# A change to a kernel

A Trainium2 kernel in raw Bass. Each change is traced through the code before it is run; then its result is given, and at the end why.

## The inputs

From the reference program:

~~~python
D_MODEL = 1024
BATCH = 1
SEQ = 512
DEPTH = 1
DEC_BATCH = 8
DEC_SEQ = 8
PAST_LEN = 4096
PAGE_SIZE = 128
N_BRANCH = 4
BR_WIDTH = D_MODEL // 2
SGU_GROUPS = 4
SGU_CHUNK = 128
SGU_GDIM = BR_WIDTH // SGU_GROUPS
LRU_HEADS = 4
LRU_HDIM = BR_WIDTH // LRU_HEADS
CONV_W = 4
LRU_C = 8.0
POOL_WINDOWS = (2, 4, 8, 16)
POOL_GROUPS = len(POOL_WINDOWS)
POOL_GDIM = BR_WIDTH // POOL_GROUPS
POOL_BUF = max(POOL_WINDOWS) - 1
HG_HEADS = 4
HG_DK = BR_WIDTH // HG_HEADS
HG_DV = BR_WIDTH // HG_HEADS
HG_CHUNK = 64
N_MEM = 256
X_HEADS = 4
X_HDIM = D_MODEL // X_HEADS
N_EXPERTS = 16
N_GROUPS = 4
EXPERTS_PER_GROUP = N_EXPERTS // N_GROUPS
TOP_K = 2
D_EXPERT = D_MODEL // 2
DN_ALPHA = (2 * DEPTH) ** 0.25
DN_BETA = (8 * DEPTH) ** -0.25
LN_EPS = 1e-5
RMS_EPS = 1e-6
SPLIT_POINTS = tuple(BR_WIDTH * k for k in range(1, 10))
IN_WIDTH = 9 * BR_WIDTH + N_BRANCH * D_MODEL
kernel_name = 'hybrid_gated_sgu_rglru_pool_hgrn2_moe_step'
~~~

The reference program's inputs, by name, type and shape:

~~~text
x_prompt: float32 [1, 512, 1024]
x_sample: float32 [8, 8, 1024]
mem_prompt: float32 [1, 256, 1024]
cache_mem_k: float32 [1, 8, 256, 4, 256]
cache_mem_v: float32 [1, 8, 256, 4, 256]
state_conv: float32 [1, 8, 3, 512]
state_rglru: float32 [1, 8, 512]
state_pool: float32 [1, 8, 15, 512]
state_hgrn: float32 [1, 8, 4, 128, 128]
ln_in_g: float32 [1024]
ln_in_b: float32 [1024]
w_in: float32 [1, 1024, 8704]
b_in: float32 [1, 8704]
sgu_ln_g: float32 [1, 512]
sgu_ln_b: float32 [1, 512]
sgu_w: float32 [1, 4, 128, 128]
sgu_b: float32 [1, 4, 128]
conv_w: float32 [1, 4, 512]
conv_b: float32 [1, 512]
lru_wr: float32 [1, 4, 128, 128]
lru_br: float32 [1, 512]
lru_wi: float32 [1, 4, 128, 128]
lru_bi: float32 [1, 512]
lru_lambda: float32 [1, 512]
pool_w: float32 [1, 4, 128, 128]
pool_b: float32 [1, 512]
pool_scale: float32 [1, 512]
hgrn_lb: float32 [1, 512]
hgrn_norm_g: float32 [1, 128]
w_branch: float32 [1, 4, 512, 1024]
w_out: float32 [1, 1024, 1024]
x_wq: float32 [1, 1024, 1024]
x_wk: float32 [1, 1024, 1024]
x_wv: float32 [1, 1024, 1024]
x_wo: float32 [1, 1024, 1024]
ln_g: float32 [1, 3, 1024]
ln_b: float32 [1, 3, 1024]
router_w: float32 [1024, 16]
router_b: float32 [16]
e_wg: float32 [1, 16, 1024, 512]
e_wu: float32 [1, 16, 1024, 512]
e_wd: float32 [1, 16, 512, 1024]
~~~

## The kernel

This version passes the check below. Parts that the changes do not touch are left out, as marked.

~~~python
from contextlib import ExitStack
import numpy as np
import concourse.bass as bass
from concourse import mybir
F32 = mybir.dt.float32
I32 = mybir.dt.int32
ALU = mybir.AluOpType
ACT = mybir.ActivationFunctionType
AX = mybir.AxisListType.X
D = 1024
W = 512
TP = 512
NSEQ, LSEQ = 8, 8
TS = NSEQ * LSEQ
T = TP + TS
P = 128
KD = D // P
KW = W // P
TILES = [P] * (TP // P) + [TS]
NT = len(TILES)
HALF = T // 2
PP = HALF * 2 - TP
PH = HALF - PP
NMEM, XH, XD = 256, 4, 256
NE, NG, EPG, DE = 16, 4, 4, 512
ALPHA = 2.0 ** 0.25
LN_EPS, RMS_EPS = 1e-5, 1e-6
CONV_W, POOL_BUF = 4, 15
WINDOWS = (2, 4, 8, 16)
LRU_C = 8.0
LEVELS = (64, 32, 16, 8, 4, 2, 1)
SLOT = 2048
ITEMS = TP // P + NSEQ
MOE_T = 24
GU, GV, GY, GX, GC, GQ, GF, GI, GO, GZ = range(10)
PAR_BIN = 0
PAR_CW = 68
PAR_CB = PAR_CW + CONV_W * KW
PAR_BR, PAR_BI, PAR_LAM, PAR_PB, PAR_PS = (PAR_CB + 4 * k for k in range(1, 6))
PAR_NG = PAR_PS + 4
PAR_N = PAR_NG + 1
C_ID, C_ONE, C_TRI, C_STRI, C_MASK = 0, 128, 256, 384, 512
C_RH = C_MASK + 7 * 128
C_RL = C_RH + T
C_BLK = C_RL + T
C_RC = C_BLK + NSEQ
C_N = C_RC + 4 * 16
# ... lines 48 to 72 left out
    def add(name, bank):
        uses[name] = (bank, count[bank])
        count[bank] += 1
    turn = {"low": 0, "high": 0}
    def low(name):
        add(name, turn["low"] % 4)
        turn["low"] += 1
    def high(name):
        add(name, 4 + turn["high"] % 4)
        turn["high"] += 1
# ... lines 83 to 104 left out
    for item in range(ITEMS + 1):
# ... lines 106 to 125 left out
    moe_base = list(count)
    return uses, merge_base, moe_base
def z_units():
    out = [("go", h) for h in range(KW)] + [(g, j) for j in range(KW) for g in ("xb", "c")]
    out += [(g, j) for j in range(KW) for g in ("yg", "u")] + [("v", t) for t in range(NT)]
    return out
# ... lines 132 to 183 left out
    before = len(plan)
# ... lines 185 to 193 left out
RING = 6
MERGE_LAST = (7, 3, 7, 15, 11, 15)
def trunk(nc, x_p, x_s, mem, ck, cv, st_conv, st_h, st_pool, st_hg, ln_in_g, ln_in_b, w_in, b_in, sgu_g, sgu_b_ln,
# ... lines 197 to 199 left out
    uses, merge_base, moe_base = psum_schedule()
    steps = mixer_steps()
    chunks, first_merge, landed_all = weight_plan()
    moe_landed = landed_all + [0] * RING
    chunk = {name: (slot, value) for name, slot, value, _ in chunks}
    x0_d = nc.dram_tensor("x0_scratch", (T, D), F32, kind="Internal").ap()
    x2_d = nc.dram_tensor("x2_scratch", (T, D), F32, kind="Internal").ap()
    tab_d = nc.dram_tensor("token_of_slot", ((MOE_T + 2) * P, 1), I32, kind="Internal").ap()
    ys_d = nc.dram_tensor("expert_rows", (MOE_T * P, D), F32, kind="Internal").ap()
    with ExitStack() as ctx:
        base = 16512
        def place(name, at, shape, dtype=F32):
            size = int(np.prod(shape[1:]))
            assert base + 4 * (at + size) <= 229344, name
            return nc.alloc_sbuf_tensor_at(name, shape, dtype, offset=base + 4 * at, align_bytes=4)
        def sem(name):
            return ctx.enter_context(nc.semaphore(name))
# ... lines 217 to 235 left out
        x_tok = place("x_tok", 42944, [P, NT, D])
# ... lines 237 to 275 left out
        NRING = 12
        mring = place("mring", 0, [P, NRING, SLOT])
        xg = place("xg", 24576, [P, 2, D])
        xgT = place("xgT", 26624, [P, 2, KD, P])
        hs = place("hs", 28672, [P, 2, DE])
        hT = place("hT", 29696, [P, 2, 4, P])
        y_out = place("y_out", 30720, [P, 2, D])
# ... lines 283 to 285 left out
        c2 = place("c2", 42000, [P, C2_N])
        rbias = place("rbias", 42400, [P, NE])
        cols = place("cols", 42424, [P, 12, 20])
        ints = place("ints", 42664, [P, 5, 8], I32)
        eid = place("eid", 42704, [P, MOE_T], I32)
        eidf = place("eidf", 42728, [P, MOE_T])
        table = place("table", 42752, [P, MOE_T + 2], I32)
        zeros_i = place("zeros_i", 42784, [P, MOE_T + 2], I32)
        bank = [ctx.enter_context(nc.psum_tensor(f"bank{b}", [P, 512], F32)) for b in range(8)]
        full = [sem(f"bank{b}_full") for b in range(8)]
        free = [sem(f"bank{b}_free") for b in range(8)]
        passed = sem("loop_wait_passed")
        landed = [sem(f"ring{k}_landed") for k in range(RING)]
        def acquire(eng, name):
            b, n = uses[name]
            if n:
                eng.wait_ge(free[b], n)
            return bank[b], full[b]
        def loop_wait(eng, semaphore, value):
            eng.wait_ge(semaphore, value)
            eng.sem_inc(passed, 1)
        def attention_item(item):
            if item < TP // P:
                return P, P * item, 0, item == 0
            b = item - TP // P
            return LSEQ, TP + LSEQ * b, (1 + b) % 2, True
        def arrived(eng, name):
            b, n = uses[name]
            eng.wait_ge(full[b], n + 1)
            return bank[b], free[b]
        ld_x, ld_rows, ld_cst, ld_par, ld_raw, ld_small, ld_bias = (
# ... lines 317 to 337 left out
        def w1024(w, c):
            return w[0].rearrange("(k p) n -> p k n", p=P)[:, :, 256 * c:256 * c + 256]
        def slot_k8(k):
            return ring[:, k, :].rearrange("p (k n) -> p k n", k=KD)
        def slot_k4(k):
            return ring[:, k, :].rearrange("p (k n) -> p k n", k=KW)
        def xp_prompt(t, j, at):
            return t[:, j, at:at + TP]
        kv_landed, att_max, att_exp, att_prob = ([sem("memory_set0_landed"), sem("memory_set1_landed")], sem("scores_max"),
                                                 sem("scores_exp"), sem("probabilities"))
        x2_stored, rt_landed, rt_logit, rt_chosen, rt_slots, rt_eid = (
            sem("x2_stored"), sem("router_inputs_landed"), sem("router_scores"), sem("experts_chosen"),
            sem("slots_written"), sem("tile_experts"))
        table_step, xg_idx, xg_landed = sem("slot_table"), sem("gather_index"), [sem("rows0_gathered"), sem("rows1_gathered")]
        ys_stored, yab_landed = [sem("expert_rows0_stored"), sem("expert_rows1_stored")], [sem("pair0_gathered"), sem("pair1_gathered")]
        landed_hi = [sem(f"ring{k}_landed") for k in range(RING, 2 * RING)]
        mlanded = landed + landed_hi
        combined = sem("expert_rows_combined")
        PAR_LOADS, RAW_LOADS, SMALL_LOADS = 9, 4 + NSEQ, 3
        block = ctx.enter_context(nc.Block())
        @block.sync
        def _(sp):
            sp.dma_start(mem_tok[:], mem[0].rearrange("(m p) n -> p m n", p=P)).then_inc(mem_landed, 16)
            def slot_free(n):
                if n >= RING:
                    last = chunks[n - RING][3]
                    if last is None:
                        i, k = divmod(n - RING - first_merge, 6)
                        u = MERGE_LAST[k]
                        b = 2 + u % 2
                        sp.wait_ge(full[b], merge_base[b] + 8 * i + u // 2 + 1)
                    else:
                        b, use = uses[last]
                        sp.wait_ge(full[b], use + 1)
            def load(n, parts):
                slot_free(n)
                for dst, src in parts:
                    sp.dma_start(dst, src).then_inc(landed[chunks[n][1]], 16)
            n = 0
            for w in (x_wk, x_wv):
# ... lines 378 to 380 left out
            def columns(g, at, size):
                return win[:, :, g * W + at:g * W + at + size]
            def pair(n, ga, gb, j):
                s = slot_k8(chunks[n][1])
                load(n, [(s[:, :, 0:P], columns(ga, j * P, P)), (s[:, :, P:2 * P], columns(gb, j * P, P))])
# ... lines 386 to 404 left out
            def merge_parts(br, k):
                s = (first_merge + k) % RING
                if k % 3 == 0:
                    src = w_branch[0, bass.ds(br, 1), :, (k // 3) * 512:(k // 3) * 512 + 512]
                    return slot_k4(s), src.rearrange("a (k p) n -> p (a k) n", p=P)
                c = (k // 3) * 2 + k % 3 - 1
                return slot_k8(s), win[:, :, bass.ds(GZ * W + br * D + 256 * c, 256)]
# ... lines 412 to 414 left out
            with sp.Fori(1, 4) as i:
                for k in range(6):
                    u = MERGE_LAST[k]
                    b = 2 + u % 2
                    loop_wait(sp, full[b], i * 8 + (merge_base[b] - 8 + u // 2 + 1))
                    dst, src = merge_parts(3 - i, k)
                    sp.dma_start(dst, src).then_inc(landed[(first_merge + k) % RING], 16)
            n += 18
            for w in (w_out, x_wq, x_wo):
# ... lines 424 to 426 left out
            assert n == len(chunks)
            def expert_parts(e, u, k):
                s = mring[:, 6 * u + k, :]
                if k < 4:
                    w = (e_wg, e_wu)[k // 2][0, bass.ds(e, 1), :, 256 * (k % 2):256 * (k % 2) + 256]
                    return s.rearrange("p (k n) -> p k n", k=KD), w.rearrange("a (k p) n -> p (a k) n", p=P)
                w = e_wd[0, bass.ds(e, 1), :, 512 * (k - 4):512 * (k - 4) + 512]
                return s.rearrange("p (k n) -> p k n", k=KW), w.rearrange("a (k p) n -> p (a k) n", p=P)
            chunk_bank = (0, 0, 1, 1, 5, 6)
            sp.wait_ge(rt_eid, 1)
            for u in range(2):
                e = sp.value_load(eid[0:1, u:u + 1], min_val=0, max_val=NE - 1)
                for k in range(6):
                    if u == 0:
                        b, use = uses[chunks[len(chunks) - RING + (k - len(chunks)) % RING][3]]
                        sp.wait_ge(full[b], use + 1)
                    dst, src = expert_parts(e, u, k)
                    sp.dma_start(dst, src).then_inc(mlanded[6 * u + k], 16)
            with sp.Fori(1, MOE_T // 2) as i:
                for u in range(2):
                    e = sp.value_load(eid[0:1, bass.ds(i * 2 + u, 1)], min_val=0, max_val=NE - 1)
                    for k in range(6):
                        b = chunk_bank[k]
                        loop_wait(sp, full[b], i * 2 + (moe_base[b] + u - 1))
                        dst, src = expert_parts(e, u, k)
                        sp.dma_start(dst, src).then_inc(mlanded[6 * u + k], 16)
        @block.scalar
        def _(act):
            seen = [0]
            def link(ins):
                seen[0] += 1
                ins.then_inc(act_step, 1)
                act.wait_ge(act_step, seen[0])
            def copy_out(name, dst, cols, rows=P):
                ps, fr = arrived(act, name)
                act.activation(dst, ps[0:rows, cols[0]:cols[1]] if len(dst.shape) == 2 else
                               ps[0:rows, cols[0]:cols[1]].rearrange("p (a b) -> p a b", a=dst.shape[1]),
                               ACT.Copy).then_inc(fr, 1)
            act.dma_start(cst[:], cst_in).then_inc(ld_cst, 16)
            copy_out("par", pc[:, 0:PAR_N], (0, PAR_N))
            copy_out("pst", pst[:], (0, 480))
            ps, fr = arrived(act, "cst")
            for j in range(KW):
                dst = xpad[:, j, 3 + TP:].rearrange("p (b t) -> p b t", b=NSEQ)[:, :, 0:3]
                act.activation(dst, ps[:, 24 * j:24 * j + 24].rearrange("p (b t) -> p b t", b=NSEQ), ACT.Copy)
            act.activation(h0[:], ps[:, 96:128].rearrange("p (a b) -> p a b", a=KW), ACT.Copy).then_inc(fr, 1)
            copy_out("sgw", swT[:], (0, 512))
            copy_out("wbd", sbT[0:TS], (0, 256), TS)
            for k in range(4):
                copy_out(f"memT{k}", memT[:, 2 * k:2 * k + 2, :], (0, 512))
            def deviation(n, rows):
                act.wait_ge(ln_var, n + 1)
                o = 16 * (n % 2)
                act.activation(small[0:rows, o + 15:o + 16], small[0:rows, o + 14:o + 15], ACT.Sqrt).then_inc(ln_std, 1)
# ... lines 481 to 553 left out
            def released(eng, name):
                b, n = uses[name]
                eng.wait_ge(free[b], n + 1)
# ... lines 557 to 600 left out
            def layer_out(n_ln, names, dst):
                for t in range(NT):
                    deviation(n_ln + t, TILES[t])
                for t in range(NT):
                    for s in range(2):
                        copy_out(f"{names}{t}{'ab'[s]}", dst[:, 4 * s:4 * s + 4, t * P:t * P + TILES[t]], (0, 4 * TILES[t]))
# ... lines 607 to 630 left out
            for t in range(NT):
                ps, fr = arrived(act, f"rt{t}")
                if t == 0:
                    act.wait_ge(rt_logit, 1)
                act.activation(rsc[0:TILES[t], 0, NE * t:NE * t + NE], ps[0:TILES[t], 0:NE], ACT.Sigmoid).then_inc(fr, 1)
            def turn_rows(n_expr, u):
                loop_wait(act, full[2], n_expr + (moe_base[2] + 1))
                act.activation(xgT[:, u, 0:4, :], bank[2][:, :].rearrange("p (a b) -> p a b", a=4), ACT.Copy).then_inc(free[2], 1)
            act.wait_ge(full[2], moe_base[2] + 1)
            act.activation(xgT[:, 0, 0:4, :], bank[2][:, :].rearrange("p (a b) -> p a b", a=4), ACT.Copy).then_inc(free[2], 1)
            act.sem_inc(ys_stored[0], 16)
            act.sem_inc(ys_stored[1], 16)
            with act.Fori(0, MOE_T // 2) as i:
                for u in range(2):
                    n = i * 2 + u
                    loop_wait(act, full[0], i * 2 + (moe_base[0] + u + 1))
                    act.activation(hs[:, u, :], bank[0][:, :], ACT.Silu).then_inc(free[0], 1)
                    turn_rows(i * 2 + (u + 1), 1 - u)
                    loop_wait(act, full[4], i * 2 + (moe_base[4] + u + 1))
                    act.activation(hT[:, u], bank[4][:, :].rearrange("p (a b) -> p a b", a=4), ACT.Copy).then_inc(free[4], 1)
                    loop_wait(act, full[5], i * 2 + (moe_base[5] + u + 1))
                    loop_wait(act, ys_stored[u], i * 16 + 16)
                    act.activation(y_out[:, u, 0:512], bank[5][:, :], ACT.Copy).then_inc(free[5], 1)
                    loop_wait(act, free[5], i * 2 + (moe_base[5] + u + 1))
                    loop_wait(act, free[6], i * 2 + (moe_base[6] + u + 1))
                    act.dma_start(ys_d[bass.ds(i * (2 * P) + u * P, P), :], y_out[:, u, :]).then_inc(ys_stored[u], 16)
            for t in range(NT):
                deviation(n_ln + 2 * NT + t, TILES[t])
        @block.tensor
        def _(pe):
            ident = cst[:, C_ID:C_ID + P]
            def mm(out, lhsT, rhs, start, stop):
                return pe.matmul(out, lhsT, rhs, start=start, stop=stop)
            def released(name):
                b, n = uses[name]
                pe.wait_ge(free[b], n + 1)
            def arrived_chunk(name):
                slot, value = chunk[name]
                pe.wait_ge(landed[slot], value)
                return slot
# ... lines 671 to 673 left out
            ps, fu = acquire(pe, "par")
            pe.transpose(ps[:, 0:PAR_N], par[0:PAR_N, :], ident[0:PAR_N, 0:PAR_N]).then_inc(fu, 1)
            pe.wait_ge(ld_raw, 16 * RAW_LOADS)
            ps, fu = acquire(pe, "pst")
# ... lines 678 to 712 left out
            def turn_tokens(name, source, t, ready, value):
                pe.wait_ge(ready, value)
                rows = TILES[t]
                for s in range(2):
                    ps, fu = acquire(pe, f"{name}{t}{'ab'[s]}")
                    for e in range(4):
                        c = 4 * s + e
                        m = pe.transpose(ps[:, rows * e:rows * e + rows], source[0:rows, t, P * c:P * c + P],
                                         ident[0:rows, 0:rows])
                    m.then_inc(fu, 1)
# ... lines 723 to 809 left out
            def level(name, sname, left, right):
                ps, fu = acquire(pe, name)
                for c in range(4):
                    m = mm(ps[:, P * c:P * c + P], left[:, P * c:P * c + P], right[:, P * c:P * c + P], True, True)
                m.then_inc(fu, 1)
                if sname:
                    ps, fu = acquire(pe, sname)
                    mm(ps[0:TS, 0:TS], left[:, TP:T], right[:, TP:T], True, True).then_inc(fu, 1)
            def both(weights, x, names):
                ps, fu = acquire(pe, names[0])
                mm(ps[:, :], weights, x[:, 0:TP], True, True).then_inc(fu, 1)
                ps, fu = acquire(pe, names[1])
                mm(ps[:, 0:TS], weights, x[:, TP:T], True, True).then_inc(fu, 1)
# ... lines 823 to 881 left out
            def token_major(name, x, w, t):
                rows = TILES[t]
                for s in range(2):
                    ps, fu = acquire(pe, f"{name}{t}{'ab'[s]}")
                    for c in range(2):
                        slot = arrived_chunk(f"{w}{2 * s + c}")
                        for k in range(KD):
                            m = mm(ps[0:rows, 256 * c:256 * c + 256], x[:, k, P * t:P * t + rows], slot_k8(slot)[:, k, :],
                                   k == 0, k == KD - 1)
                    m.then_inc(fu, 1)
# ... lines 892 to 985 left out
            m.then_inc(fu, 1)
            def turn_gathered(u):
                for s in range(2):
                    for e in range(4):
                        c = 4 * s + e
                        m = pe.transpose(bank[2 + s][:, P * e:P * e + P], xg[:, u, P * c:P * c + P], ident)
                    m.then_inc(full[2 + s], 1)
            pe.wait_ge(xg_landed[0], 16)
            pe.wait_ge(free[2], moe_base[2])
            pe.wait_ge(free[3], moe_base[3])
            turn_gathered(0)
            with pe.Fori(0, MOE_T // 2) as i:
                for u in range(2):
                    loop_wait(pe, free[2], i * 2 + (moe_base[2] + u + 1))
                    loop_wait(pe, free[3], i * 2 + (moe_base[3] + u + 1))
                    for g in range(2):
                        loop_wait(pe, free[g], i * 2 + (moe_base[g] + u))
                        for c in range(2):
                            k6 = 6 * u + 2 * g + c
                            loop_wait(pe, mlanded[k6], i * 16 + (moe_landed[k6] + 16))
                            w = mring[:, k6, :].rearrange("p (k n) -> p k n", k=KD)
                            for k in range(KD):
                                m = mm(bank[g][:, 256 * c:256 * c + 256], xgT[:, u, k, :], w[:, k, :], k == 0, k == KD - 1)
                        m.then_inc(full[g], 1)
                    loop_wait(pe, xg_landed[1 - u], i * 16 + (16 + 16 * u))
                    turn_gathered(1 - u)
                    loop_wait(pe, free[1], i * 2 + (moe_base[1] + u + 1))
                    loop_wait(pe, free[4], i * 2 + (moe_base[4] + u))
                    for e in range(4):
                        m = pe.transpose(bank[4][:, P * e:P * e + P], hs[:, u, P * e:P * e + P], ident)
                    m.then_inc(full[4], 1)
                    loop_wait(pe, free[4], i * 2 + (moe_base[4] + u + 1))
                    for s in range(2):
                        k6 = 6 * u + 4 + s
                        loop_wait(pe, free[5 + s], i * 2 + (moe_base[5 + s] + u))
                        loop_wait(pe, mlanded[k6], i * 16 + (moe_landed[k6] + 16))
                        w = mring[:, k6, :].rearrange("p (k n) -> p k n", k=KW)
                        for k in range(KW):
                            m = mm(bank[5 + s][:, :], hT[:, u, k, :], w[:, k, :], k == 0, k == KW - 1)
                        m.then_inc(full[5 + s], 1)
        @block.vector
        def _(dve):
            seen = [0]
            def link(ins):
                seen[0] += 1
                ins.then_inc(dve_step, 1)
                dve.wait_ge(dve_step, seen[0])
            def released(name):
                b, n = uses[name]
                dve.wait_ge(free[b], n + 1)
            n_ln = [0]
            def norm_stats(x, rows):
                o = 16 * (n_ln[0] % 2)
                size = x.shape[-1]
                pieces = size // 512
                for k in range(pieces):
                    ins = dve.bn_stats(small[0:rows, o + 6 * k:o + 6 * k + 6], x[:, 512 * k:512 * k + 512])
                    link(ins)
                link(dve.bn_aggr(small[0:rows, o + 12:o + 14], small[0:rows, o:o + 6 * pieces]))
                dve.tensor_scalar(small[0:rows, o + 14:o + 15], small[0:rows, o + 13:o + 14], LN_EPS, None,
                                  ALU.add).then_inc(ln_var, 1)
                n_ln[0] += 1
            def norm_apply(n, x, g, b, rows, done):
                o = 16 * (n % 2)
                dve.wait_ge(ln_std, n + 1)
                link(dve.reciprocal(small[0:rows, o + 14:o + 15], small[0:rows, o + 15:o + 16]))
                link(dve.tensor_scalar(x, x, small[0:rows, o + 12:o + 13], small[0:rows, o + 14:o + 15],
                                       ALU.subtract, ALU.mult))
                link(dve.tensor_tensor(x, x, g[0:rows], ALU.mult))
                dve.tensor_tensor(x, x, b[0:rows], ALU.add).then_inc(done, 1)
            def norm_tiles(get, g, b, done, before=None):
                first = n_ln[0]
                for t in range(NT + 1):
                    if t < NT:
                        if before:
                            before(t)
                        norm_stats(get(t), TILES[t])
                    if t:
                        norm_apply(first + t - 1, get(t - 1), g, b, TILES[t - 1], done)
# ... lines 1065 to 1067 left out
            def cview(col, rows, shape):
                return cst[0:rows, col:col + shape[1]].unsqueeze(1).to_broadcast([rows, shape[0], shape[1]])
# ... lines 1070 to 1150 left out
                        def cut(t, side):
                            return t[:, 0:size].rearrange("p (a u c) -> p a u c", u=2, c=step)[:, :, side, :]
# ... lines 1153 to 1180 left out
            LP, LS = POOL_BUF + TP, POOL_BUF + LSEQ
# ... lines 1182 to 1191 left out
                def prompt(t):
                    return t[:, POOL_BUF:LP]
                def samples(t):
                    return t[:, LP:].rearrange("p (b t) -> p b t", b=NSEQ)[:, :, POOL_BUF:]
# ... lines 1196 to 1237 left out
                def cw(k):
                    return pc[:, PAR_CW + KW * k + j:PAR_CW + KW * k + j + 1]
# ... lines 1240 to 1314 left out
            def freed(name, ins):
                b, n = uses[name]
                ins.then_inc(free[b], 1)
                dve.wait_ge(free[b], n + 1)
            def residual(name, t):
                rows = TILES[t]
                for s in range(2):
                    ps, _ = arrived(dve, f"{name}{t}{'ab'[s]}")
                    x = x_tok[0:rows, t, 512 * s:512 * s + 512]
                    freed(f"{name}{t}{'ab'[s]}", dve.scalar_tensor_tensor(x, x, ALPHA, ps[0:rows, :], ALU.mult, ALU.add))
            def tile_of(t):
                return x_tok[0:TILES[t], t, :]
# ... lines 1327 to 1329 left out
            for item in range(ITEMS + 1):
# ... lines 1331 to 1343 left out
                                        ps[:, 0:4 * r].rearrange("p (a c) -> p a c", a=4)).then_inc(fr, 1)
                if item < ITEMS:
                    released(f"S{item}a")
                    released(f"S{item}b")
                    link(dve.reciprocal(m[:, 8:12], m[:, 4:8]))
                    dve.tensor_tensor(p, p, m[:, 8:12].unsqueeze(2).to_broadcast([rows, XH, NMEM]), ALU.mult).then_inc(att_prob, 1)
            released(f"PT{ITEMS - 1}a")
            released(f"PT{ITEMS - 1}b")
            dve.wait_ge(att_prob, ITEMS)
            dve.memset(rsc[:], 0.0).then_inc(rt_logit, 1)
            dve.wait_ge(ld_rows, 144)
            norm_tiles(tile_of, lng, lnb, ln_out, lambda t: residual("att", t))
            for t in range(NT):
# ... lines 1357 to 1361 left out
            def by(a, size):
                return a.rearrange("p (a c) -> p a c", c=size)
            def first_max(v, mx, out, rest, n):
                link(dve.tensor_tensor(arr["equal"][:, 0:4 * n].rearrange("p (a c) -> p a c", c=4), v,
                                       mx.unsqueeze(2).to_broadcast([P, n, 4]), ALU.is_equal))
                eq = arr["equal"][:, 0:4 * n].rearrange("p (a c) -> p a c", c=4)
                dve.tensor_copy(out[:, :, 0], eq[:, :, 0])
                link(dve.tensor_scalar(rest, eq[:, :, 0], -1.0, 1.0, ALU.mult, ALU.add))
                for k in range(1, 4):
                    link(dve.tensor_tensor(out[:, :, k], eq[:, :, k], rest, ALU.mult))
                    if k < 3:
                        link(dve.tensor_tensor(rest, rest, out[:, :, k], ALU.subtract))
# ... lines 1374 to 1384 left out
            dve.tensor_tensor(by(arr["chosen"], EPG), by(arr["chosen"], EPG),
                              col["gbest"].unsqueeze(2).to_broadcast([P, NT * NG, EPG]), ALU.mult).then_inc(rt_chosen, 1)
            dve.wait_ge(rt_chosen, 1)
            link(dve.tensor_tensor(arr["weight"], arr["score"], arr["chosen"], ALU.mult))
# ... lines 1389 to 1405 left out
            link(dve.tensor_scalar(starts, starts, float(P), 1.0, ALU.mult, ALU.add))
            grid = rsc[0:1, 11:17, :].rearrange("p a b -> p (a b)")[:, 0:MOE_T * NE].rearrange("p (a c) -> p a c", c=NE)
            link(dve.tensor_tensor(grid, c2[0:1, C2_TILE:C2_TILE + MOE_T * NE].rearrange("p (a c) -> p a c", c=NE),
                                   ends[0:1].unsqueeze(1).to_broadcast([1, MOE_T, NE]), ALU.is_ge))
            link(dve.tensor_reduce(eidf[0:1, :], grid, AX, ALU.add))
            link(dve.tensor_scalar(eidf[0:1, :], eidf[0:1, :], float(NE - 1), None, ALU.min))
            dve.tensor_copy(eid[0:1, :], eidf[0:1, :]).then_inc(rt_eid, 1)
            ps, fr = arrived(dve, "pos")
            slot = by(arr["slot"], NE)
            for a, z, rows in ((0, NT - 1, P), (NT - 1, NT, TS)):
                ins = dve.tensor_tensor(slot[0:rows, a:z], by(ps[0:rows, 0:NT * NE], NE)[:, a:z],
                                        starts[0:rows].unsqueeze(1).to_broadcast([rows, z - a, NE]), ALU.add)
                if a == 0:
# ... lines 1419 to 1431 left out
            link(dve.tensor_scalar(col["mx"][:, 0:NT], col["mx"][:, 0:NT], -1.0, None, ALU.add))
            dve.tensor_copy(ints[:, 0, 0:NT], col["mx"][:, 0:NT])
            dve.tensor_copy(ints[:, 1, 0:NT], col["sum"][:, 0:NT])
            dve.tensor_copy(ints[:, 2, 0:NT], c2[:, C2_TOK:C2_TOK + NT]).then_inc(rt_slots, 1)
            dve.wait_ge(full[3], moe_base[3] + 1)
            dve.tensor_copy(xgT[:, 0, 4:8, :], bank[3][:, :].rearrange("p (a b) -> p a b", a=4)).then_inc(free[3], 1)
            with dve.Fori(0, MOE_T // 2) as i:
                for u in range(2):
                    loop_wait(dve, full[1], i * 2 + (moe_base[1] + u + 1))
                    loop_wait(dve, free[0], i * 2 + (moe_base[0] + u + 1))
                    dve.tensor_tensor(hs[:, u, :], hs[:, u, :], bank[1][:, :], ALU.mult).then_inc(free[1], 1)
                    loop_wait(dve, full[3], i * 2 + (moe_base[3] + u + 2))
                    dve.tensor_copy(xgT[:, 1 - u, 4:8, :], bank[3][:, :].rearrange("p (a b) -> p a b", a=4)).then_inc(free[3], 1)
                    loop_wait(dve, full[6], i * 2 + (moe_base[6] + u + 1))
                    loop_wait(dve, ys_stored[u], i * 16 + 16)
                    dve.tensor_copy(y_out[:, u, 512:1024], bank[6][:, :]).then_inc(free[6], 1)
            dve.wait_ge(ld_rows, 176)
            def combine(t):
                rows = TILES[t]
                x = tile_of(t)
                link(dve.tensor_scalar(x, x, ALPHA, None, ALU.mult))
                dve.wait_ge(yab_landed[t % 2], 32 * (t // 2 + 1))
                for y, w in ((ya, "wa"), (yb, "wb")):
                    ins = dve.scalar_tensor_tensor(x, y[0:rows, t % 2, :], col[w][0:rows, t:t + 1], x, ALU.mult, ALU.add)
                    if y is ya:
                        link(ins)
                ins.then_inc(combined, 1)
                dve.wait_ge(combined, t + 1)
            norm_tiles(tile_of, lng, lnb, ln_out, combine)
        @block.gpsimd
        def _(pool):
            def rows_of(ap):
                return ap.unsqueeze(0).broadcast_to([P, ap.shape[0]])
            def load_rows(dst, src, s=None):
                pool.dma_start(dst, rows_of(src)).then_inc(s or ld_rows, 16)
            for t in range(4):
                pool.dma_start(x_tok[:, t, :], x_p[0, P * t:P * t + P, :]).then_inc(ld_x, 16)
            pool.dma_start(x_tok[0:TS, 4, :], x_s.rearrange("b t d -> (b t) d")).then_inc(ld_x, 16)
            load_rows(lng[:], ln_in_g)
            load_rows(lnb[:], ln_in_b)
# ... lines 1472 to 1503 left out
            def released(name):
                b, n = uses[name]
                pool.wait_ge(free[b], n + 1)
            def add_bias(buf, rows, name):
                pool.wait_ge(ld_bias, 32)
                for t in range(NT):
                    released(f"{name}{t}_0")
                    v = buf[0:TILES[t], t, :]
                    pool.tensor_tensor(v, v, rows[0:TILES[t]], ALU.add).then_inc(biased, 1)
# ... lines 1513 to 1527 left out
            LP, LS = POOL_BUF + TP, POOL_BUF + LSEQ
# ... lines 1529 to 1554 left out
            for dst, src in outs:
                pool.dma_start(dst, src).then_inc(out_stored, 16)
            pool.wait_ge(sgu_done, KW)
            pool.wait_ge(v_normed, NT + 2)
            for t in range(NT):
                pool.dma_start(x_tok[0:TILES[t], t, :], x0_d[P * t:P * t + TILES[t], :]).then_inc(ld_x, 16)
            load_rows(lng[:], ln_g[0, 0])
            load_rows(lnb[:], ln_b[0, 0])
# ... lines 1563 to 1578 left out
                if item == 4:
                    pool.wait_ge(ln_out, 2 * NT)
                    load_rows(lng[:], ln_g[0, 1])
                    load_rows(lnb[:], ln_b[0, 1])
                pool.dma_start(kv_k[kset][:], ks.rearrange("(m p) h d -> p m (h d)", p=P)).then_inc(kv_landed[kset], 16)
                pool.dma_start(kv_v[kset][:], vs.rearrange("(m p) h d -> p m (h d)", p=P)).then_inc(kv_landed[kset], 16)
            pool.wait_ge(rt_logit, 1)
            pool.dma_start(c2[:], cst2_in).then_inc(rt_landed, 16)
            pool.dma_start(rbias[:], rows_of(rt_b)).then_inc(rt_landed, 16)
            pool.memset(zeros_i[:], 0).then_inc(zeroed, 1)
            pool.wait_ge(zeroed, 5)
            pool.dma_start(tab_d.rearrange("(p c) a -> p (c a)", p=P), zeros_i[:]).then_inc(table_step, 16)
            for t in range(NT):
                pool.wait_ge(ln_out, 2 * NT + t + 1)
                pool.dma_start(x2_d[P * t:P * t + TILES[t], :], x_tok[0:TILES[t], t, :]).then_inc(x2_stored, 16)
            pool.wait_ge(ln_out, 3 * NT)
            load_rows(lng[:], ln_g[0, 2])
# ... lines 1596 to 1598 left out
            for t in range(NT):
                for k in range(2):
                    rows = TILES[t]
                    pool.indirect_dma_start(tab_d, bass.IndirectOffsetOnAxis(ap=ints[0:rows, k, t:t + 1], axis=0),
                                            ints[0:rows, 2, t:t + 1], None).then_inc(table_step, 16)
            pool.wait_ge(table_step, 16 + 16 * 2 * NT)
            pool.dma_start(table[:], tab_d.rearrange("(c p) a -> p (c a)", p=P), allow_slow_non_contiguous=True).then_inc(table_step, 16)
            pool.wait_ge(table_step, 16 + 16 * (2 * NT + 1))
            pool.wait_ge(x2_stored, 16 * NT)
            def gather(index, u):
                return pool.indirect_dma_start(xg[:, u, :], None, x2_d, bass.IndirectOffsetOnAxis(ap=index, axis=0))
            gather(table[:, 0:1], 0).then_inc(xg_landed[0], 16)
            with pool.Fori(0, MOE_T // 2) as i:
                for u in range(2):
                    loop_wait(pool, full[3], i * 2 + (moe_base[3] + u))
                    pool.tensor_copy(ints[:, 3 + u, 0:1], table[:, bass.ds(i * 2 + (u + 1), 1)]).then_inc(xg_idx, 1)
                    loop_wait(pool, xg_idx, i * 2 + (u + 1))
                    gather(ints[:, 3 + u, 0:1], 1 - u).then_inc(xg_landed[1 - u], 16)
            for u in range(2):
                pool.wait_ge(ys_stored[u], 16 + 16 * (MOE_T // 2))
            for t in range(NT):
                rows = TILES[t]
                if t >= 2:
                    pool.wait_ge(combined, t - 1)
                for k, y in enumerate((ya, yb)):
                    pool.indirect_dma_start(y[0:rows, t % 2, :], None, ys_d,
                                            bass.IndirectOffsetOnAxis(ap=ints[0:rows, k, t:t + 1], axis=0)).then_inc(yab_landed[t % 2], 16)
            for t in range(NT):
                pool.wait_ge(ln_out, 3 * NT + t + 1)
                dst = y_p[0, P * t:P * t + P, :] if t < NT - 1 else y_s.rearrange("b t d -> (b t) d")
                pool.dma_start(dst, x_tok[0:TILES[t], t, :]).then_inc(out_stored, 16)
            pool.wait_ge(out_stored, 16 * (7 + NT))
            pool.wait_ge(hg_stored, 32 * KW)
_INS = ["x_prompt", "x_sample", "mem_prompt", "cache_mem_k", "cache_mem_v", "state_conv", "state_rglru", "state_pool",
# ... lines 1633 to 1636 left out
_OUTS = [(1, TP, D), (NSEQ, LSEQ, D), (1, 1, NMEM, XH, XD), (1, 1, NMEM, XH, XD), (1, 1, CONV_W - 1, W), (1, 1, W),
         (1, 1, POOL_BUF, W), (1, 1, KW, P, P), (1, NSEQ, CONV_W - 1, W), (1, NSEQ, W), (1, NSEQ, POOL_BUF, W),
         (1, NSEQ, KW, P, P), (1, NSEQ, LSEQ, W)]
def kernel(**inputs):
# ... lines 1641 to 1648 left out
    for name, a in named:
        arrays[f"in_{name}_dram"] = a
        args.append(nc.dram_tensor(f"in_{name}_dram", a.shape, _mybir.dt.from_np(a.dtype), kind="ExternalInput").ap())
    for i, shape in enumerate(_OUTS):
        args.append(nc.dram_tensor(f"out_{i}_dram", shape, _mybir.dt.float32, kind="ExternalOutput").ap())
# ... lines 1654 to 1657 left out
~~~

## The check

Each version is built for the chip and then run in the instruction-level simulator with its race detector on. The run must end, and the outputs must be finite and agree with the reference within bounds. A version can fail by a data race, a semaphore race, a deadlock, NaN or inf, wrong values, a read of memory that it has not written, or a refusal by the build. The simulator fills memory that was never written with NaN and refuses most reads of bytes that still belong to an earlier tile. The race detector takes semaphore waits and drains, with what follows from them, as order. Queue order serves between TensorE's matmuls and transposes, except in the row-tile case below; on another engine it does not order a compute instruction's write after an earlier compute instruction's read, whatever the distance. It also counts as data races, when nothing orders them, two engines on one PSUM bank and 32-partition quadrant, reads included; two matmuls from different row tiles of one tiling mode into one bank and quadrant; and two Pool instructions in which different Q7 cores both read or both write the same 16 partitions, the cores being counted from each operand's start partition. A wait on an engine's compute instruction covers its earlier compute instructions. Most reads of SBUF or PSUM bytes last written under another tensor's name are refused, padding included.

## Change 1, to the kernel above

~~~diff
--- before.py
+++ after.py
@@ -31,6 +31,7 @@
 LEVELS = (64, 32, 16, 8, 4, 2, 1)
 SLOT = 2048
 ITEMS = TP // P + NSEQ
+MOE_MIN = 2 * T // 128
 MOE_T = 24
 GU, GV, GY, GX, GC, GQ, GF, GI, GO, GZ = range(10)
 PAR_BIN = 0
@@ -289,6 +290,7 @@
         ints = place("ints", 42664, [P, 5, 8], I32)
         eid = place("eid", 42704, [P, MOE_T], I32)
         eidf = place("eidf", 42728, [P, MOE_T])
+        used_tiles = place("used_tiles", 42816, [P, 1], I32)
         table = place("table", 42752, [P, MOE_T + 2], I32)
         zeros_i = place("zeros_i", 42784, [P, MOE_T + 2], I32)
         bank = [ctx.enter_context(nc.psum_tensor(f"bank{b}", [P, 512], F32)) for b in range(8)]
@@ -304,6 +306,9 @@
         def loop_wait(eng, semaphore, value):
             eng.wait_ge(semaphore, value)
             eng.sem_inc(passed, 1)
+        def tiles_used(eng):
+            eng.wait_ge(rt_eid, 1)
+            return eng.value_load(used_tiles[0:1, 0:1], min_val=0, max_val=MOE_T)
         def attention_item(item):
             if item < TP // P:
                 return P, P * item, 0, item == 0
@@ -353,6 +358,7 @@
         landed_hi = [sem(f"ring{k}_landed") for k in range(RING, 2 * RING)]
         mlanded = landed + landed_hi
         combined = sem("expert_rows_combined")
+        rows_filled = sem("unused_tiles_filled")
         PAR_LOADS, RAW_LOADS, SMALL_LOADS = 9, 4 + NSEQ, 3
         block = ctx.enter_context(nc.Block())
         @block.sync
@@ -442,14 +448,16 @@
                         sp.wait_ge(full[b], use + 1)
                     dst, src = expert_parts(e, u, k)
                     sp.dma_start(dst, src).then_inc(mlanded[6 * u + k], 16)
+            used = tiles_used(sp)
             with sp.Fori(1, MOE_T // 2) as i:
                 for u in range(2):
-                    e = sp.value_load(eid[0:1, bass.ds(i * 2 + u, 1)], min_val=0, max_val=NE - 1)
-                    for k in range(6):
-                        b = chunk_bank[k]
-                        loop_wait(sp, full[b], i * 2 + (moe_base[b] + u - 1))
-                        dst, src = expert_parts(e, u, k)
-                        sp.dma_start(dst, src).then_inc(mlanded[6 * u + k], 16)
+                    with sp.If(i * 2 + u < used):
+                        e = sp.value_load(eid[0:1, bass.ds(i * 2 + u, 1)], min_val=0, max_val=NE - 1)
+                        for k in range(6):
+                            b = chunk_bank[k]
+                            loop_wait(sp, full[b], i * 2 + (moe_base[b] + u - 1))
+                            dst, src = expert_parts(e, u, k)
+                            sp.dma_start(dst, src).then_inc(mlanded[6 * u + k], 16)
         @block.scalar
         def _(act):
             seen = [0]
@@ -640,20 +648,24 @@
             act.activation(xgT[:, 0, 0:4, :], bank[2][:, :].rearrange("p (a b) -> p a b", a=4), ACT.Copy).then_inc(free[2], 1)
             act.sem_inc(ys_stored[0], 16)
             act.sem_inc(ys_stored[1], 16)
+            used = tiles_used(act)
             with act.Fori(0, MOE_T // 2) as i:
                 for u in range(2):
-                    n = i * 2 + u
-                    loop_wait(act, full[0], i * 2 + (moe_base[0] + u + 1))
-                    act.activation(hs[:, u, :], bank[0][:, :], ACT.Silu).then_inc(free[0], 1)
-                    turn_rows(i * 2 + (u + 1), 1 - u)
-                    loop_wait(act, full[4], i * 2 + (moe_base[4] + u + 1))
-                    act.activation(hT[:, u], bank[4][:, :].rearrange("p (a b) -> p a b", a=4), ACT.Copy).then_inc(free[4], 1)
-                    loop_wait(act, full[5], i * 2 + (moe_base[5] + u + 1))
-                    loop_wait(act, ys_stored[u], i * 16 + 16)
-                    act.activation(y_out[:, u, 0:512], bank[5][:, :], ACT.Copy).then_inc(free[5], 1)
-                    loop_wait(act, free[5], i * 2 + (moe_base[5] + u + 1))
-                    loop_wait(act, free[6], i * 2 + (moe_base[6] + u + 1))
-                    act.dma_start(ys_d[bass.ds(i * (2 * P) + u * P, P), :], y_out[:, u, :]).then_inc(ys_stored[u], 16)
+                    with act.If(i * 2 + u < used):
+                        n = i * 2 + u
+                        loop_wait(act, full[0], i * 2 + (moe_base[0] + u + 1))
+                        act.activation(hs[:, u, :], bank[0][:, :], ACT.Silu).then_inc(free[0], 1)
+                        turn_rows(i * 2 + (u + 1), 1 - u)
+                        loop_wait(act, full[4], i * 2 + (moe_base[4] + u + 1))
+                        act.activation(hT[:, u], bank[4][:, :].rearrange("p (a b) -> p a b", a=4), ACT.Copy).then_inc(free[4], 1)
+                        loop_wait(act, full[5], i * 2 + (moe_base[5] + u + 1))
+                        loop_wait(act, ys_stored[u], i * 16 + 16)
+                        act.activation(y_out[:, u, 0:512], bank[5][:, :], ACT.Copy).then_inc(free[5], 1)
+                        loop_wait(act, free[5], i * 2 + (moe_base[5] + u + 1))
+                        loop_wait(act, free[6], i * 2 + (moe_base[6] + u + 1))
+                        act.dma_start(ys_d[bass.ds(i * (2 * P) + u * P, P), :], y_out[:, u, :]).then_inc(ys_stored[u], 16)
+                    with act.If(i * 2 + u >= used):
+                        act.sem_inc(ys_stored[u], 16)
             for t in range(NT):
                 deviation(n_ln + 2 * NT + t, TILES[t])
         @block.tensor
@@ -994,35 +1006,37 @@
             pe.wait_ge(free[2], moe_base[2])
             pe.wait_ge(free[3], moe_base[3])
             turn_gathered(0)
+            used = tiles_used(pe)
             with pe.Fori(0, MOE_T // 2) as i:
                 for u in range(2):
-                    loop_wait(pe, free[2], i * 2 + (moe_base[2] + u + 1))
-                    loop_wait(pe, free[3], i * 2 + (moe_base[3] + u + 1))
-                    for g in range(2):
-                        loop_wait(pe, free[g], i * 2 + (moe_base[g] + u))
-                        for c in range(2):
-                            k6 = 6 * u + 2 * g + c
+                    with pe.If(i * 2 + u < used):
+                        loop_wait(pe, free[2], i * 2 + (moe_base[2] + u + 1))
+                        loop_wait(pe, free[3], i * 2 + (moe_base[3] + u + 1))
+                        for g in range(2):
+                            loop_wait(pe, free[g], i * 2 + (moe_base[g] + u))
+                            for c in range(2):
+                                k6 = 6 * u + 2 * g + c
+                                loop_wait(pe, mlanded[k6], i * 16 + (moe_landed[k6] + 16))
+                                w = mring[:, k6, :].rearrange("p (k n) -> p k n", k=KD)
+                                for k in range(KD):
+                                    m = mm(bank[g][:, 256 * c:256 * c + 256], xgT[:, u, k, :], w[:, k, :], k == 0, k == KD - 1)
+                            m.then_inc(full[g], 1)
+                        loop_wait(pe, xg_landed[1 - u], i * 16 + (16 + 16 * u))
+                        turn_gathered(1 - u)
+                        loop_wait(pe, free[1], i * 2 + (moe_base[1] + u + 1))
+                        loop_wait(pe, free[4], i * 2 + (moe_base[4] + u))
+                        for e in range(4):
+                            m = pe.transpose(bank[4][:, P * e:P * e + P], hs[:, u, P * e:P * e + P], ident)
+                        m.then_inc(full[4], 1)
+                        loop_wait(pe, free[4], i * 2 + (moe_base[4] + u + 1))
+                        for s in range(2):
+                            k6 = 6 * u + 4 + s
+                            loop_wait(pe, free[5 + s], i * 2 + (moe_base[5 + s] + u))
                             loop_wait(pe, mlanded[k6], i * 16 + (moe_landed[k6] + 16))
-                            w = mring[:, k6, :].rearrange("p (k n) -> p k n", k=KD)
-                            for k in range(KD):
-                                m = mm(bank[g][:, 256 * c:256 * c + 256], xgT[:, u, k, :], w[:, k, :], k == 0, k == KD - 1)
-                        m.then_inc(full[g], 1)
-                    loop_wait(pe, xg_landed[1 - u], i * 16 + (16 + 16 * u))
-                    turn_gathered(1 - u)
-                    loop_wait(pe, free[1], i * 2 + (moe_base[1] + u + 1))
-                    loop_wait(pe, free[4], i * 2 + (moe_base[4] + u))
-                    for e in range(4):
-                        m = pe.transpose(bank[4][:, P * e:P * e + P], hs[:, u, P * e:P * e + P], ident)
-                    m.then_inc(full[4], 1)
-                    loop_wait(pe, free[4], i * 2 + (moe_base[4] + u + 1))
-                    for s in range(2):
-                        k6 = 6 * u + 4 + s
-                        loop_wait(pe, free[5 + s], i * 2 + (moe_base[5 + s] + u))
-                        loop_wait(pe, mlanded[k6], i * 16 + (moe_landed[k6] + 16))
-                        w = mring[:, k6, :].rearrange("p (k n) -> p k n", k=KW)
-                        for k in range(KW):
-                            m = mm(bank[5 + s][:, :], hT[:, u, k, :], w[:, k, :], k == 0, k == KW - 1)
-                        m.then_inc(full[5 + s], 1)
+                            w = mring[:, k6, :].rearrange("p (k n) -> p k n", k=KW)
+                            for k in range(KW):
+                                m = mm(bank[5 + s][:, :], hT[:, u, k, :], w[:, k, :], k == 0, k == KW - 1)
+                            m.then_inc(full[5 + s], 1)
         @block.vector
         def _(dve):
             seen = [0]
@@ -1347,6 +1361,7 @@
                     released(f"S{item}b")
                     link(dve.reciprocal(m[:, 8:12], m[:, 4:8]))
                     dve.tensor_tensor(p, p, m[:, 8:12].unsqueeze(2).to_broadcast([rows, XH, NMEM]), ALU.mult).then_inc(att_prob, 1)
+            dve.wait_ge(rows_filled, 16)
             released(f"PT{ITEMS - 1}a")
             released(f"PT{ITEMS - 1}b")
             dve.wait_ge(att_prob, ITEMS)
@@ -1409,6 +1424,7 @@
                                    ends[0:1].unsqueeze(1).to_broadcast([1, MOE_T, NE]), ALU.is_ge))
             link(dve.tensor_reduce(eidf[0:1, :], grid, AX, ALU.add))
             link(dve.tensor_scalar(eidf[0:1, :], eidf[0:1, :], float(NE - 1), None, ALU.min))
+            dve.tensor_copy(used_tiles[0:1, :], ends[0:1, NE - 1:NE])
             dve.tensor_copy(eid[0:1, :], eidf[0:1, :]).then_inc(rt_eid, 1)
             ps, fr = arrived(dve, "pos")
             slot = by(arr["slot"], NE)
@@ -1435,16 +1451,18 @@
             dve.tensor_copy(ints[:, 2, 0:NT], c2[:, C2_TOK:C2_TOK + NT]).then_inc(rt_slots, 1)
             dve.wait_ge(full[3], moe_base[3] + 1)
             dve.tensor_copy(xgT[:, 0, 4:8, :], bank[3][:, :].rearrange("p (a b) -> p a b", a=4)).then_inc(free[3], 1)
+            used = tiles_used(dve)
             with dve.Fori(0, MOE_T // 2) as i:
                 for u in range(2):
-                    loop_wait(dve, full[1], i * 2 + (moe_base[1] + u + 1))
-                    loop_wait(dve, free[0], i * 2 + (moe_base[0] + u + 1))
-                    dve.tensor_tensor(hs[:, u, :], hs[:, u, :], bank[1][:, :], ALU.mult).then_inc(free[1], 1)
-                    loop_wait(dve, full[3], i * 2 + (moe_base[3] + u + 2))
-                    dve.tensor_copy(xgT[:, 1 - u, 4:8, :], bank[3][:, :].rearrange("p (a b) -> p a b", a=4)).then_inc(free[3], 1)
-                    loop_wait(dve, full[6], i * 2 + (moe_base[6] + u + 1))
-                    loop_wait(dve, ys_stored[u], i * 16 + 16)
-                    dve.tensor_copy(y_out[:, u, 512:1024], bank[6][:, :]).then_inc(free[6], 1)
+                    with dve.If(i * 2 + u < used):
+                        loop_wait(dve, full[1], i * 2 + (moe_base[1] + u + 1))
+                        loop_wait(dve, free[0], i * 2 + (moe_base[0] + u + 1))
+                        dve.tensor_tensor(hs[:, u, :], hs[:, u, :], bank[1][:, :], ALU.mult).then_inc(free[1], 1)
+                        loop_wait(dve, full[3], i * 2 + (moe_base[3] + u + 2))
+                        dve.tensor_copy(xgT[:, 1 - u, 4:8, :], bank[3][:, :].rearrange("p (a b) -> p a b", a=4)).then_inc(free[3], 1)
+                        loop_wait(dve, full[6], i * 2 + (moe_base[6] + u + 1))
+                        loop_wait(dve, ys_stored[u], i * 16 + 16)
+                        dve.tensor_copy(y_out[:, u, 512:1024], bank[6][:, :]).then_inc(free[6], 1)
             dve.wait_ge(ld_rows, 176)
             def combine(t):
                 rows = TILES[t]
@@ -1582,6 +1600,11 @@
                     load_rows(lnb[:], ln_b[0, 1])
                 pool.dma_start(kv_k[kset][:], ks.rearrange("(m p) h d -> p m (h d)", p=P)).then_inc(kv_landed[kset], 16)
                 pool.dma_start(kv_v[kset][:], vs.rearrange("(m p) h d -> p m (h d)", p=P)).then_inc(kv_landed[kset], 16)
+                if item == 6:
+                    spare = MOE_T - MOE_MIN
+                    pool.dma_start(ys_d[MOE_MIN * P:].rearrange("(t p) n -> p t n", p=P),
+                                   x_tok[:, 0:1, :].to_broadcast([P, spare, D])).then_inc(rows_filled, 16)
+            pool.wait_ge(rows_filled, 16)
             pool.wait_ge(rt_logit, 1)
             pool.dma_start(c2[:], cst2_in).then_inc(rt_landed, 16)
             pool.dma_start(rbias[:], rows_of(rt_b)).then_inc(rt_landed, 16)
@@ -1608,12 +1631,14 @@
             def gather(index, u):
                 return pool.indirect_dma_start(xg[:, u, :], None, x2_d, bass.IndirectOffsetOnAxis(ap=index, axis=0))
             gather(table[:, 0:1], 0).then_inc(xg_landed[0], 16)
+            used = tiles_used(pool)
             with pool.Fori(0, MOE_T // 2) as i:
                 for u in range(2):
-                    loop_wait(pool, full[3], i * 2 + (moe_base[3] + u))
-                    pool.tensor_copy(ints[:, 3 + u, 0:1], table[:, bass.ds(i * 2 + (u + 1), 1)]).then_inc(xg_idx, 1)
-                    loop_wait(pool, xg_idx, i * 2 + (u + 1))
-                    gather(ints[:, 3 + u, 0:1], 1 - u).then_inc(xg_landed[1 - u], 16)
+                    with pool.If(i * 2 + u < used):
+                        loop_wait(pool, full[3], i * 2 + (moe_base[3] + u))
+                        pool.tensor_copy(ints[:, 3 + u, 0:1], table[:, bass.ds(i * 2 + (u + 1), 1)]).then_inc(xg_idx, 1)
+                        loop_wait(pool, xg_idx, i * 2 + (u + 1))
+                        gather(ints[:, 3 + u, 0:1], 1 - u).then_inc(xg_landed[1 - u], 16)
             for u in range(2):
                 pool.wait_ge(ys_stored[u], 16 + 16 * (MOE_T // 2))
             for t in range(NT):
~~~

### Trace

1. Hunks in order.
- Constant `MOE_MIN = 2 * T // 128`.
- New SBUF word `used_tiles` at 42816, `[P, 1]` I32.
- Helper `tiles_used`: waits `rt_eid >= 1`, then loads the word into a register.
- New semaphore `rows_filled`.
- SP: weight loads of tile n = 2i+u go under `If(n < used)`.
- ACT: the tile body goes under the same If; a second If adds 16 to `ys_stored[u]` for skipped tiles.
- PE: the tile body goes under If.
- DVE: a wait on `rows_filled` after attention; a copy of `ends[0:1, 15:16]` to `used_tiles`; the tile body under If.
- Pool: at item 6, a DMA from `x_tok` to `ys_d[1152:]`, with a wait after the item loop; the gathers under If.

2. Constants. T = 512 + 64 = 576, so MOE_MIN = 1152 // 128 = 9. There are 1152 (token, expert) pairs. The sum over 16 experts of ceil(c/128) is at least 9 and below 9 + 16 = 25, so `used` lies in 9..24. `max_val=MOE_T` is 24. Tiles 0 to 8 always run.

3. Space. `zeros_i` covers 42784..42809, `used_tiles` is word 42816, and `x_tok` starts at 42944. No printed placement covers 42816. Lines 237 to 275 and 283 to 285 are left out, so any buffer there cannot be checked.

4. Does `ends[15]` hold a tile count? `grid` is `C2_TILE >= ends`, and its sum over experts becomes the expert id of a tile. So `ends` is the running inclusive count in tiles, and its last entry is the total. `starts` is scaled by P separately, and `ends` is read by `grid` after that scaling, so it is not the scaled array. The copy converts a small exact fp32 integer to I32, in SBUF on partition 0, which is legal on VectorE.

5. Is the word visible to five engines? The writer is `dve.tensor_copy(used_tiles[0:1, :], ...)`, directly before `dve.tensor_copy(eid...).then_inc(rt_eid, 1)`. The check states that a wait on an engine's compute instruction covers its earlier compute instructions. Each reader, DVE included, executes `eng.wait_ge(rt_eid, 1)` first. There is one increment and the target is 1, so no other increment can meet it. The readers read the name that was written.

6. Do all engines skip the same set? SP, ACT, PE, DVE and Pool all test `i * 2 + u < used` on the same word. Take used = 11. Tiles 0 to 10 run, so u=0 has trips 0..5 and u=1 has trips 0..4. The skipped tiles form a suffix, so every value based on `i * 2 + moe_base` is reached by the same increments as before.

7. First trip, n=0. PE has turned tile 0 outside the loop. `free[2]` must reach base+1 and `free[3]` base+1, supplied by the ACT and DVE copies before their loops. `tiles_used` stands after those copies on ACT and DVE and after `turn_gathered(0)` on PE. Could that placement close a cycle? `rt_eid` is raised by DVE in the routing phase, before DVE waits for `full[3]`, and it depends on none of the loops. The wait is already satisfied there.

8. Last used tile, n=10, i=5, u=0. PE needs `xg_landed[1] >= 5*16 + 16 = 96`. Pool adds to `xg_landed[1]` in each u=0 trip, so trips 0..5 give 96, the sixth from the gather for tile 11 issued under n=10. Its column is `table[:, 11]`. In the extreme case used=24 the column is 24, inside the 26 columns. PE raises `full[2]` and `full[3]` for that extra turn, and ACT `turn_rows` and DVE `full[3] >= i*2 + base + u + 2` consume it in the same tile. Nothing is left waiting.

9. SP, n=10: `full[b] >= 10 + base - 1` is tile 8's use of the bank, released by PE. SP issues trips only for n < used, and PE's `mlanded[k6] >= i*16 + moe_landed + 16` at i=5 counts the load before the loop plus trips 1..5, six loads. It matches.

10. `ys_stored`. The target at the end is 16 + 16*12 = 208. For u=1 with used=11: the initial 16, five DMAs of 16, and skipped trips i=5..11, seven of 16: 16 + 80 + 112 = 208. For u=0: 16 + 96 + 6*16 = 208. No deadlock.

11. Can the immediate `act.sem_inc(ys_stored[u], 16)` stand in for a DMA still in flight? The Trainium skill page "DMA: Bandwidth & Descriptors" warns that with two in-flight contributors on one semaphore an intermediate value does not tell which landed. The intermediate waits are ACT's and DVE's `ys_stored[u] >= i*16 + 16`, both inside used tiles. The last one for u=1 is at i=4, value 80. ACT stores that tile only after `loop_wait(act, free[6], ...)`, which DVE raises after its own `ys_stored` wait has passed. The skip increments come later still in ACT's program. The only later wait is Pool's 208, which equals the full sum, so it needs every DMA's 16. Neither a semaphore race nor an early read of `ys_d` follows.

12. The fill. The destination has 3072 - 1152 = 1920 rows, viewed as 128 x 15 x 1024; the source is `x_tok[:, 0:1, :]` broadcast to the same shape. Partitions come from dim 0, and the repeated source is permitted by the DMA page while each destination element is named once. Each run is 4 KiB and there are 1920 of them, about 120 per engine.

13. Is the fill's source complete and stable? Pool waits `ln_out >= 2 * NT` at item 4, so `x_tok` tile 0 holds a finished norm on all 128 rows at item 6. The loop header lies in lines left out; the test on item 4 shows that it counts attention items. The next writer of `x_tok` is `residual("att", t)`, on DVE, after `dve.wait_ge(rows_filled, 16)`. That closes the write after read.
   Could the new DVE wait hang? It stands after DVE's whole item loop, while Pool's fill needs only earlier attention progress, and Pool's own wait follows its loop.

14. Fill against ACT's stores to rows from 1152 up. DVE passes `rows_filled`, then computes routing and raises `rt_eid`; ACT passes `rt_eid` before its loop. The write over the filled rows is ordered. Pool's `ya`/`yb` gathers come after its own `rows_filled` wait and the 208.

15. Values and unwritten memory. A chosen pair's slot lies below `used * P`, so gathers take rows stored by ACT. Rows of skipped tiles hold finite filler, and rows 0..1151 are all stored because used >= 9. So a read bounded by the whole `ys_d` finds nothing unwritten.

16. Indentation on PE: `m.then_inc(full[g], 1)` stays in the g loop outside c, and `full[5 + s]` stays in the s loop. Counts per tile are unchanged. The PSUM handoffs keep their `full`/`free` pairs, so no bank gains a second concurrent engine.

17. Weighing. Nothing found fails. The riskiest new access is the fill's read of `x_tok` beside the attention residual, closed by `dve.wait_ge(rows_filled, 16)`; next is the early credit on `ys_stored`, closed by the exact total 208. What remains is the unseen placement around word 42816 and the builder's handling of `If` within `Fori`. The forecast is that the version will pass.

Verdict before the run: it passes the check (chance of passing: 83 in 100).

### Result

The version passed the check.

## Why change 1 passed

A near version failed with a data race:

~~~text
RaceCondition: Single-core race (core 0)
WRITE(table_129) without proper synchronization with prior op READ(used_tiles_128) which is SP_sequencer instruction #165, but this WRITE is only synchronized with SP_sequencer instructions through #140. The current op is SDMA packets on SWDGE queue 0 (qPoolDynamic) engines 0,1,2,3,4,5,6,7,8,9,10,11,12,13,14,15 (#110 on engine 0).
Prior Instruction I-357 :  SP TensorLoad wait:S[tile_experts]>=1 out=[R[SP_tmp_load_used_tiles_128_356]] in=[dt.int32@used_tiles_128_set:[[1, 1], [1, 1]]] 
[cut]
~~~

From that version to this one:

~~~diff
--- before.py
+++ after.py
@@ -32,4 +32,5 @@
 SLOT = 2048
 ITEMS = TP // P + NSEQ
+MOE_MIN = 2 * T // 128
 MOE_T = 24
 GU, GV, GY, GX, GC, GQ, GF, GI, GO, GZ = range(10)
@@ -290,5 +291,5 @@
         eid = place("eid", 42704, [P, MOE_T], I32)
         eidf = place("eidf", 42728, [P, MOE_T])
-        used_tiles = place("used_tiles", 42752, [P, 1], I32)
+        used_tiles = place("used_tiles", 42816, [P, 1], I32)
         table = place("table", 42752, [P, MOE_T + 2], I32)
         zeros_i = place("zeros_i", 42784, [P, MOE_T + 2], I32)
@@ -358,4 +359,5 @@
         mlanded = landed + landed_hi
         combined = sem("expert_rows_combined")
+        rows_filled = sem("unused_tiles_filled")
         PAR_LOADS, RAW_LOADS, SMALL_LOADS = 9, 4 + NSEQ, 3
         block = ctx.enter_context(nc.Block())
@@ -663,4 +665,6 @@
                         loop_wait(act, free[6], i * 2 + (moe_base[6] + u + 1))
                         act.dma_start(ys_d[bass.ds(i * (2 * P) + u * P, P), :], y_out[:, u, :]).then_inc(ys_stored[u], 16)
+                    with act.If(i * 2 + u >= used):
+                        act.sem_inc(ys_stored[u], 16)
             for t in range(NT):
                 deviation(n_ln + 2 * NT + t, TILES[t])
@@ -1358,4 +1362,5 @@
                     link(dve.reciprocal(m[:, 8:12], m[:, 4:8]))
                     dve.tensor_tensor(p, p, m[:, 8:12].unsqueeze(2).to_broadcast([rows, XH, NMEM]), ALU.mult).then_inc(att_prob, 1)
+            dve.wait_ge(rows_filled, 16)
             released(f"PT{ITEMS - 1}a")
             released(f"PT{ITEMS - 1}b")
@@ -1596,4 +1601,9 @@
                 pool.dma_start(kv_k[kset][:], ks.rearrange("(m p) h d -> p m (h d)", p=P)).then_inc(kv_landed[kset], 16)
                 pool.dma_start(kv_v[kset][:], vs.rearrange("(m p) h d -> p m (h d)", p=P)).then_inc(kv_landed[kset], 16)
+                if item == 6:
+                    spare = MOE_T - MOE_MIN
+                    pool.dma_start(ys_d[MOE_MIN * P:].rearrange("(t p) n -> p t n", p=P),
+                                   x_tok[:, 0:1, :].to_broadcast([P, spare, D])).then_inc(rows_filled, 16)
+            pool.wait_ge(rows_filled, 16)
             pool.wait_ge(rt_logit, 1)
             pool.dma_start(c2[:], cst2_in).then_inc(rt_landed, 16)
~~~

The easiest thing to break is the home of the new word. Five engines read `used_tiles` into a register, and `tiles_used` gives each only `eng.wait_ge(rt_eid, 1)` before the read. The load itself raises no semaphore, so another engine's later write to those bytes is safe only if a later signal from the reading engine orders it.

The passing line is `used_tiles = place("used_tiles", 42816, [P, 1], I32)`. `table` has 26 words, 42752 to 42777, and `zeros_i` has 42784 to 42809. Word 42816 lies past both and below `x_tok` at 42944.

The near version placed the word at 42752, the first word of `table`. Its message names the pair: the SWDGE write of `table_129` against SP's TensorLoad I-357 of `used_tiles_128`. The load is SP instruction #165, and the write is ordered with SP only through #140. That write is Pool's `pool.dma_start(table[:], tab_d...)`, whose printed wait is on `table_step`, which SP does not raise. The rule, from the message and the check, is that another engine's write needs order after an earlier read of the same bytes, from semaphore waits and drains with what follows from them.

On a chip the overlap does harm even when SP wins. Pool reads the word after waiting for `table_step` and issuing its first gather through `table`, and PE reads it after `xg_landed[0]`. Both would take a table entry as the tile count (not run).

The trace in hindsight. The forecast was right. Step 3 decided it by placing word 42816 between `zeros_i` and `x_tok`, though it left out the range of `table`, 42752 to 42777, where the near version failed. Step 5 covers the other half, writer before readers. Recounted: 208 on both `ys_stored` semaphores for used = 11, 96 on `xg_landed[1]`, and 1920 filled rows all hold. Step 17 ranked the fill's read of `x_tok` as riskiest; the neighbouring run points to the address, though it had no fill and so does not test that access. Step 3 (unseen placements), step 4 (how `ends` is built) and step 13 (the item loop's header) leaned on left-out lines. The pass settles for the simulator the doubts about word 42816 and about `If` inside `Fori`.

To carry over. When a change adds a word at a fixed SBUF address that several engines load into registers, compare its word range with every neighbour's full extent. If another buffer shares it, look for an order from each engine's read to that buffer's next write.
